# A change to a kernel

A Trainium2 kernel in raw Bass. Each change is traced through the code before it is run; then its result is given, and at the end why.

## The inputs

From the reference program:

~~~python
D_MODEL = 1024
BATCH = 1
SEQ = 512
DEPTH = 2
CTX_LEN = 256
GRID_W = 64
Q_BLOCK = 128
RET_CHUNK = 128
ROPE_BASE = 10000.0
NORM_EPS = 1e-6
N_MOD = 6
RET_HEADS = 4
RET_DK = 128
RET_DV = 256
RET_DECAY_START = 5.0
RET_BWD_OFFSET = 0.5
MLA_HEADS = 8
MLA_Q_RANK = 256
MLA_KV_RANK = 256
MLA_NOPE = 64
MLA_ROPE = 32
MLA_V = 128
GQA_HEADS = 8
GQA_KV_HEADS = 2
GQA_HD = 128
FFN_HIDDEN = ((8 * D_MODEL + 3 * 256 - 1) // (3 * 256)) * 256
RET_W = RET_HEADS * RET_DV
MLA_W = MLA_HEADS * MLA_V
GQA_W = GQA_HEADS * GQA_HD
N_BRANCH = 3
IN_SIZES = (
    RET_HEADS * RET_DK,
    RET_HEADS * RET_DK,
    RET_W,
    RET_W,
    MLA_Q_RANK,
    MLA_KV_RANK,
    MLA_ROPE,
    GQA_W,
    GQA_KV_HEADS * GQA_HD,
    GQA_KV_HEADS * GQA_HD,
    N_BRANCH * D_MODEL,
)
IN_DIM = sum(IN_SIZES)
kernel_name = 'hybrid_ret_mla_gqa_dit_trunk'
_drawn_inputs = setup_inputs
def setup_inputs(seed: int = 0) -> dict:
    key = jax.random.key(seed)
    ks = jax.random.split(key, 22)
    f32 = jnp.float32
    D = D_MODEL
    def normal(k, shape, s=1.0):
        return jax.random.normal(k, shape, f32) * s
    def dense(k, shape, fan_in, gain=1.0):
        return jax.random.normal(k, shape, f32) * (gain * fan_in ** -0.5)
    def norm_gain(k, shape):
        return 1.0 + 0.02 * jax.random.normal(k, shape, f32)
    return {
        'x': normal(ks[0], (BATCH, SEQ, D)),
        'c': normal(ks[1], (BATCH, D)),
        'ctx': normal(ks[2], (BATCH, CTX_LEN, D)),
        'c_ctx': normal(ks[3], (D,)),
        'w_mod': dense(ks[4], (DEPTH, D, N_MOD * D), D, 0.5),
        'b_mod': normal(ks[5], (DEPTH, N_MOD * D), 0.02),
        'g_mix': norm_gain(ks[6], (DEPTH, D)),
        'w_in': dense(ks[7], (DEPTH, D, IN_DIM), D),
        'g_mla_q': norm_gain(ks[8], (DEPTH, MLA_Q_RANK)),
        'g_mla_kv': norm_gain(ks[9], (DEPTH, MLA_KV_RANK)),
        'w_mla_qb': dense(ks[10], (DEPTH, MLA_Q_RANK, MLA_HEADS * (MLA_NOPE + MLA_ROPE)), MLA_Q_RANK),
        'w_mla_kvb': dense(ks[11], (DEPTH, MLA_KV_RANK, MLA_HEADS * (MLA_NOPE + MLA_V)), MLA_KV_RANK),
        'g_gqa_q': norm_gain(ks[12], (DEPTH, GQA_HD)),
        'g_gqa_k': norm_gain(ks[13], (DEPTH, GQA_HD)),
        'w_ret_o': dense(ks[14], (DEPTH, RET_W, D), RET_W),
        'w_mla_o': dense(ks[15], (DEPTH, MLA_W, D), MLA_W),
        'w_gqa_o': dense(ks[16], (DEPTH, GQA_W, D), GQA_W),
        'w_out': dense(ks[17], (DEPTH, D, D), D),
        'g_ffn': norm_gain(ks[18], (DEPTH, D)),
        'w_ffn_in': dense(ks[19], (DEPTH, D, 2 * FFN_HIDDEN), D),
        'w_ffn_out': dense(ks[20], (DEPTH, FFN_HIDDEN, D), FFN_HIDDEN),
        'g_final': norm_gain(ks[21], (D,)),
    }
def setup_inputs(seed=0):
    import zlib
    import numpy as np
    out = dict(_drawn_inputs(seed))
    spreads = {}
    factors = {'g_mix': 8.0,
     'g_mla_q': 8.0,
     'g_mla_kv': 8.0,
     'w_mla_qb': 2.944,
     'g_gqa_q': 8.0,
     'g_gqa_k': 8.0,
     'g_ffn': 6.684,
     'g_final': 2.743}
    for name, (base, spread) in spreads.items():
        noise = np.random.default_rng([zlib.crc32(name.encode()), seed]).standard_normal(out[name].shape)
        drawn = base * np.exp(spread * noise) if base else spread * noise
        out[name] = jnp.asarray(drawn.astype(out[name].dtype))
    for name, factor in factors.items():
        out[name] = (out[name] * factor).astype(out[name].dtype)
    return out
~~~

## The kernel

This version passes the check below. Parts that the changes do not touch are left out, as marked.

~~~python
from contextlib import ExitStack
import numpy as np
import concourse.bass as bass
from concourse import mybir
F32 = mybir.dt.float32
F32R = mybir.dt.float32r
ALU = mybir.AluOpType
ACT = mybir.ActivationFunctionType
AX = mybir.AxisListType
P = 128
D = 1024
LAT = 512
CTX = 256
TOK = LAT + CTX
DEPTH = 2
KT = D // P
# ... lines 17 to 19 left out
RET_HEADS, RET_DK, RET_DV = 4, 128, 256
MLA_HEADS, MLA_RANK, MLA_NOPE, MLA_ROPE, MLA_V = 8, 256, 64, 32, 128
MLA_QK = MLA_NOPE + MLA_ROPE
RKT = MLA_RANK // P
GQA_HEADS, GQA_KV, GQA_HD = 8, 2, 128
FFN = 2816
FT = FFN // P
GROUPS = [(0, 8), (8, 8), (16, 6)]
N_MOD = 6
EARLY = 2 * KT
CH = KT * P
O_RQ = 0
O_RK = O_RQ + RET_HEADS * RET_DK
# ... lines 33 to 35 left out
O_CKV = O_CQ + MLA_RANK
O_KR = O_CKV + MLA_RANK
O_GQ = O_KR + MLA_ROPE
O_GK = O_GQ + GQA_HEADS * GQA_HD
O_GV = O_GK + GQA_KV * GQA_HD
O_GATE = O_GV + GQA_KV * GQA_HD
G_LAYER = 2 * KT + 2 * RKT + 2
# ... lines 43 to 47 left out
def add(a, b, times=1):
# ... lines 49 to 51 left out
    return out
# ... lines 53 to 59 stand in the diff
    out = {name: nq for name in ("s_ready", "s_max", "s_nm", "s_exp")}
# ... lines 61 to 65 left out
    for part in parts:
# ... lines 67 to 70 left out
    def phase(kind, layer, turns, per, once=(), **args):
# ... lines 72 to 75 left out
    for layer in range(DEPTH):
        full = layer < DEPTH - 1
        nt = TOK if full else LAT
# ... lines 79 to 93 left out
        head = total({"chunk": 2, "free0": 3, "k_ready": 1}, PLAIN, PLAIN, ROPED)
# ... lines 95 to 138 left out
    def __init__(self, ph, i=0, end=False):
# ... lines 140 to 142 left out
    def v(self, name, k=0):
        per = self.per.get(name, 0)
        at = self.base.get(name, 0) + k
        return at + self.i * per if per else at
# ... lines 147 to 152 left out
        self.at, self.ka, self.nq, self.first = at, ka, nq, first
    def v(self, name, m):
        n = self.nq // 2 if name[0] == "y" else self.nq
        return self.at.v(name, self.ka * n + m + 1 + (0 if self.first else LAG.get(name, 0)))
# ... lines 157 to 166 left out
def build(nc, a):
    ctx = ExitStack()
    with ctx:
        def sb(name, shape, dt=F32):
            return ctx.enter_context(nc.sbuf_tensor(name, shape, dt))
        sems = {}
        def sem(name):
            if name not in sems:
                sems[name] = ctx.enter_context(nc.semaphore(name))
            return sems[name]
        at = (nc.sbuf_base + 31) // 32 * 32
# ... lines 178 to 180 left out
        at = (nc.sbuf_base + 31) // 32 * 32
# ... lines 182 to 186 left out
        kh, kl = sb("kh", [P, TOK], F32R), sb("kl", [P, TOK], F32R)
        qh, ql = sb("qh", [P, TOK], F32R), sb("ql", [P, TOK], F32R)
        q2h, q2l = sb("q2h", [P, TOK], F32R), sb("q2l", [P, TOK], F32R)
        vh, vl = sb("vh", [P, 2, TOK], F32R), sb("vl", [P, 2, TOK], F32R)
        tmp = sb("tmp", [P, 3, TOK])
        prob = sb("prob", [P, 4, TOK])
        pth, ptl = sb("pth", [P, 6, 2 * P], F32R), sb("ptl", [P, 6, 2 * P], F32R)
        rope = sb("rope", [P, 2, LAT])
        at = (nc.sbuf_base + 31) // 32 * 32
        fence = sb("fence", [P, DEC + 8])
        dec = nc.alloc_sbuf_tensor_at("dec", [P, DEC], F32, offset=at)
        k2h = nc.alloc_sbuf_tensor_at("k2h", [P, TOK], F32R, offset=at)
        k2l = nc.alloc_sbuf_tensor_at("k2l", [P, TOK], F32R, offset=at + 4 * TOK)
# ... lines 200 to 206 stand in the diff
        bmod = sb("bmod", [P, DEPTH, N_MOD * KT])
        cvec, csil = sb("cvec", [P, KT, 2]), sb("csil", [P, KT, 2])
# ... lines 209 to 214 left out
        ps = ctx.enter_context(nc.psum_tensor("ps", [P, 8 * LAT], F32))
        BANK = LAT
        def home(kind, i, k=0):
            def at(b):
# ... lines 219 to 221 left out
                return i + (n // 2 + GQA_HEADS // GQA_KV * (n % 2))
            return at
# ... lines 224 to 230 stand in the diff
        QSUM = TOK
        ROW = 5 * BANK
# ... lines 233 to 254 left out
        def _(act):
# ... lines 256 to 266 left out
                act.wait_ge(sem("v_stat"), at.v("v_stat", k + 1))
                act.activation(tmp[0:rows, 2, 0:nt], pair(AUX)[0:rows, 0:nt], ACT.Sqrt, bias=eps[0:rows, :],
                               scale=1.0 / n).then_inc(sem("v_std"), 1)
            def roped(at, kc, kv, kf, slot, dst, rows, r0, nt, scale=1.0, before=lambda: None):
                act.wait_ge(sem("product"), at.v("chunk", kc + 1))
                act.wait_ge(sem("v_lo"), at.v("v_lo", kv))
                act.activation(tmp[0:rows, 0, 0:nt], pair(slot)[0:rows, 0:nt], ACT.Copy,
                               scale=scale).then_inc(sem(f"free{slot}"), 1)
                before()
                act.wait_ge(sem("v_full"), at.v("v_full", kf + 1))
                act.activation(dst[r0:rows, 0:nt], tmp[r0:rows, 0, 0:nt], ACT.Copy).then_inc(sem("v_hi"), 1)
            def heads(ph):
                if ph["kind"].startswith("mla"):
                    return (lambda at, kp, par: mla_head(at, kp, par, ph["nt"])), lambda par: lambda n: MLA_QK ** -0.5
                return ((lambda at, kq, par: gqa_query(at, kq, par, ph["nt"], ph["layer"])),
                        lambda par: lambda n: qsc[:, par, n:n + 1])
# ... lines 283 to 307 left out
            def y_hi(c, b, home):
                col = 2 * P * (b % (c.nq // 2))
                act.wait_ge(sem("y_ready"), c.v("y_ready", b))
                act.activation(yh[:, bass.ds(home(b), 1), col:col + 2 * P], ps[:, OUTS:OUTS + 2 * P],
                               ACT.Copy).then_inc(sem("y_hi"), 1)
            def mla_head(at, kp, par, nt):
                def fill(n):
                    if n == 0:
# ... lines 316 to 326 stand in the diff
                            sem("e_hi"), 1)
                    if n == 3:
                        split(at, 2 * kp + 2)
                        plain(at, 2 * kp + 1, 0, vh[:, par, :])
                return fill
            def gqa_query(at, kq, par, nt, layer):
                col = layer * G_LAYER + 2 * KT + 2 * RKT
                def fill(n):
                    if n == 0:
                        split(at, kq + 1)
                    if n == 1:
                        act.wait_ge(sem("product"), at.v("chunk", kq + 1))
                        act.wait_ge(sem("v_lo"), at.v("v_lo", kq))
                        act.activation(tmp[:, 0, 0:nt], pair(0)[:, 0:nt], ACT.Copy, scale=gains[:, col:col + 1])
                        act.activation(tmp[:, 2, 0:nt], pair(0)[:, 0:nt], ACT.Square).then_inc(sem("free0"), 1)
                    if n == 3:
                        act.wait_ge(sem("v_stat"), at.v("v_stat", kq + 1))
                        act.activation(qsc[:, par, 0:nt // P], ps[:, QSUM:QSUM + nt // P], ACT.Sqrt,
                                       bias=eps[:, :], scale=1.0 / GQA_HD).then_inc(sem("v_std"), 1)
                        act.wait_ge(sem("v_full"), at.v("v_full", kq + 1))
                        act.activation(queries[par][0][:, 0:nt], tmp[:, 0, 0:nt], ACT.Copy).then_inc(
                            sem("v_hi"), 1)
                return fill
# ... lines 350 to 356 left out
            def root(at, n, nt):
                act.wait_ge(sem("sq_used"), at.v("sq_used", n))
                act.activation(tmp[:, 2, 0:nt], pair(AUX)[:, 0:nt], ACT.Sqrt, bias=eps[:, :],
                               scale=1.0 / D).then_inc(sem("n_std"), 1)
# ... lines 361 to 364 left out
                               ACT.Square).then_inc(sem("o_sq"), 1)
# ... lines 366 to 377 stand in the diff
                kind, layer, at, end = ph["kind"], ph["layer"], At(ph), At(ph, end=True)
# ... lines 379 to 406 left out
                elif kind == "mla_in":
                    if layer:
                        act.wait_ge(sem("x_out"), 16 * KT)
                    act.dma_start(rope[:, :, :], a["rope"][1]).then_inc(sem("tab_in"), 16)
                    for j, (nt_j, which) in enumerate(((TOK if layer < DEPTH - 1 else LAT, 0), (TOK, 1))):
# ... lines 412 to 415 left out
                                act.wait_ge(sem("v_lo"), at.v("v_lo", 2))
# ... lines 417 to 422 left out
                        for k in range(RKT):
                            act.wait_ge(sem("v_norm"), at.v("v_norm", 2 * j + k + 1))
                            act.activation(ranks[:, which, 0, k, 0:nt_j], tmp[:, k, 0:nt_j],
# ... lines 426 to 433 stand in the diff
                    fill = head(at, 0, 0)
# ... lines 435 to 446 left out
                    act.wait_ge(sem("free1"), at.v("free1"))
                    act.dma_start(rope[:, :, :], a["rope"][0]).then_inc(sem("tab_in"), 16)
# ... lines 449 to 451 left out
                        act.wait_ge(sem("v_lo"), at.v("v_lo", j))
                        act.activation(tmp[:, 0, :], pair(0)[:, :], ACT.Copy)
                        act.activation(tmp[:, 1, :], pair(0)[:, :], ACT.Square).then_inc(sem("free0"), 1)
                        split(at, 2 * j + 2)
                        act.wait_ge(sem("product"), at.v("chunk", 2 * j + 2))
                        act.activation(prob[:, 0, :], pair(1)[:, :], ACT.Copy).then_inc(sem("free1"), 1)
# ... lines 458 to 460 left out
                        act.wait_ge(sem("v_full"), at.v("v_full", j + 1))
                        act.activation(keys[j][0][:, :], tmp[:, 0, :], ACT.Copy).then_inc(sem("v_hi"), 1)
# ... lines 463 to 470 left out
                            act.wait_ge(sem("v_lo"), at.v("v_lo"))
                            act.wait_ge(sem("y_lo"), at.v("y_lo"))
                            act.wait_ge(sem("product"), t.v("chunk", c + 1))
                            act.wait_ge(sem("free1"), t.v("free1", k - 1))
                            act.activation(tmp[:, k, 0:nt], pair(0)[:, 0:nt],
                                           ACT.Sigmoid).then_inc(sem("free0"), 1)
# ... lines 477 to 480 left out
                    act.wait_ge(sem("free1"), at.v("free1"))
# ... lines 482 to 486 left out
                        act.wait_ge(sem("v_lo"), t.v("v_lo"))
# ... lines 488 to 494 left out
                        act.activation(tmp[:, 0, 0:nt], pair(0)[:, 0:nt], ACT.Copy).then_inc(sem("free0"), 1)
# ... lines 496 to 498 left out
                        act.wait_ge(sem("v_full"), t.v("v_full", 1))
                        act.activation(qh[:, 0:nt], tmp[:, 0, 0:nt], ACT.Copy).then_inc(sem("v_hi"), 1)
# ... lines 501 to 504 left out
                                act.wait_ge(sem("v_lo"), t.v("v_lo", 2))
# ... lines 506 to 523 left out
                        act.wait_ge(sem("v_stat"), t.v("v_stat", 1))
# ... lines 525 to 527 left out
                            act.wait_ge(sem("v_full"), t.v("v_full", 3 + e))
                            act.activation(yh[:, bass.ds(2 * i + e, 1), 0:nt], prob[:, e, 0:nt],
                                           ACT.Copy).then_inc(sem("v_hi"), 1)
# ... lines 531 to 569 left out
                            act.wait_ge(sem("free1"), t.v("free1", k - 1))
                            act.activation(tmp[:, k, 0:nt], pair(0)[:, 0:nt], ACT.Silu).then_inc(sem("free0"), 1)
                            split(t, 2 * k + 2)
                            act.wait_ge(sem("free1"), t.v("free1", k + 1))
# ... lines 574 to 581 left out
        def _(dve):
# ... lines 583 to 587 left out
            def plain(at, ke, slot, hi, lo, rows=P, nt=TOK):
                dve.wait_ge(sem("e_hi"), at.v("e_hi", ke + 1))
                dve.tensor_tensor(lo[0:rows, 0:nt], pair(slot)[0:rows, 0:nt], hi[0:rows, 0:nt].bitcast(F32),
                                  ALU.subtract).then_inc(sem(f"free{slot}"), 1)
            def rstd(at, k, nt):
# ... lines 593 to 612 stand in the diff
                for n in range(c.steps(last)):
                    if n < c.nq:
# ... lines 615 to 617 left out
                        dve.tensor_reduce(mx[:, n:n + 1], ps[:, s0:s0 + w], AX.X, ALU.max).then_inc(
# ... lines 619 to 641 left out
            def y_lo(c, b, home):
                dve.wait_ge(sem("y_hi"), c.v("y_hi", b))
                col = 2 * P * (b % (c.nq // 2))
                cols = slice(col, col + 2 * P)
# ... lines 646 to 667 stand in the diff
                    if n == 0:
# ... lines 669 to 678 stand in the diff
                        plain(at, 2 * kp + 1, 0, vh[:, par, :], vl[:, par, :])
                return fill
            def gqa_query(at, kq, par, nt):
                nq = nt // P
                def fill(n):
                    if n == 0:
# ... lines 685 to 693 stand in the diff
                        dve.wait_ge(sem("v_rstd"), at.v("v_rstd", kq + 1))
# ... lines 695 to 701 stand in the diff
                    return (lambda at, kp, par: mla_head(at, kp, par, ph["nt"])), lambda par: lambda n: MLA_QK ** -0.5
                return ((lambda at, kq, par: gqa_query(at, kq, par, ph["nt"])),
                        lambda par: lambda n: qsc[:, par, n:n + 1])
            def mod_add(at, km, layer, j):
                dve.wait_ge(sem("m_fold"), at.v("m_fold", km + 1))
                dve.tensor_tensor(mods[:, layer, bass.ds(j, 1), :], ps[:, FOLD[km % 2]:FOLD[km % 2] + 2].unsqueeze(1),
                                  bmod[:, layer, bass.ds(j, 1)].unsqueeze(2).to_broadcast([P, 1, 2]),
# ... lines 709 to 715 stand in the diff
            for ph in PHASES:
# ... lines 717 to 755 left out
                elif kind == "mla_in":
                    for j, nt_j in enumerate((TOK if layer < DEPTH - 1 else LAT, TOK)):
# ... lines 758 to 764 left out
                                                     op0=ALU.mult, op1=ALU.mult).then_inc(sem("v_norm"), 1)
                        for k in range(RKT):
                            dve.wait_ge(sem("v_norm"), at.v("v_norm", 2 * j + k + 1))
                            dve.wait_ge(sem("v_hi"), at.v("v_hi", 2 * j + k + 1))
                            dve.tensor_tensor(ranks[:, j, 1, k, 0:nt_j], tmp[:, k, 0:nt_j],
                                              ranks[:, j, 0, k, 0:nt_j].bitcast(F32), ALU.subtract).then_inc(
                                sem("v_lo"), 1)
                    split(at, 5)
# ... lines 773 to 780 stand in the diff
                elif kind in ("mla_first", "gqa_first"):
                    head, scale = heads(ph)
                    fill = head(at, 0, 0)
# ... lines 784 to 794 left out
                elif kind == "gqa_in":
                    tabs += 1
                    dve.wait_ge(sem("tab_in"), 16 * tabs)
                    for j in range(GQA_KV):
# ... lines 799 to 801 left out
                        col = g0 + 2 * KT + 2 * RKT + 1
                        dve.scalar_tensor_tensor(out=tmp[:, 0, :], in0=tmp[:, 0, :], scalar=gains[:, col:col + 1],
                                                 in1=tmp[:, 2, :], op0=ALU.mult, op1=ALU.mult).then_inc(
                            sem("v_norm"), 1)
                        dve.wait_ge(sem("vt_hi"), at.v("vt_hi", j + 1))
# ... lines 807 to 813 stand in the diff
                        for k in range(2):
# ... lines 815 to 817 left out
                            dve.wait_ge(sem("free0"), t.v("free0", k + 1))
                            dve.wait_ge(sem("product"), t.v("chunk", c + 2))
                            z = xz[:, bass.ds(2 * i + k, 1), 0:nt]
                            dve.tensor_tensor(z if ph["first"] else prob[:, k:k + 1, 0:nt],
                                              pair(1)[:, 0:nt].unsqueeze(1), tmp[:, k:k + 1, 0:nt],
                                              ALU.mult).then_inc(sem("free1"), 1)
                            if not ph["first"]:
                                dve.wait_ge(sem("free1"), t.v("free1", k + 1))
# ... lines 826 to 829 left out
                elif kind == "ret":
                    split(at, 1)
                    def turn(i, last=False):
# ... lines 833 to 836 left out
# ... lines 837 to 845 stand in the diff
                        for u in range(units):
                            w = LAT if u < 6 else CTX
# ... lines 848 to 866 left out
                                              ALU.mult).then_inc(sem("v_full"), 1)
                        for e in range(2):
                            dve.wait_ge(sem("v_full"), t.v("v_full", 3 + e))
                            dve.wait_ge(sem("v_hi"), t.v("v_hi", 3 + e))
                            dve.tensor_tensor(yl[:, bass.ds(2 * i + e, 1), 0:nt], prob[:, e:e + 1, 0:nt],
                                              yh[:, bass.ds(2 * i + e, 1), 0:nt].bitcast(F32),
                                              ALU.subtract).then_inc(sem("v_lo"), 1)
# ... lines 874 to 919 left out
                            dve.wait_ge(sem("free0"), t.v("free0", k + 1))
# ... lines 921 to 923 left out
                                              ALU.mult).then_inc(sem("free1"), 1)
# ... lines 925 to 932 left out
            def attend(at, ka, nt, first=False, last=False):
                c = Tiles(at, ka, nt // P, first)
                for n in range(c.nq + last):
                    m = n - 1
                    if c.has(m):
                        w = TOK if m % c.nq < 4 else CTX
                        col = m % c.nq
                        pool.wait_ge(sem("s_rinv"), c.v("s_rinv", m))
                        pool.tensor_tensor(prob[:, c.prob(m), 0:w], prob[:, c.prob(m), 0:w],
                                           ri[:, col:col + 1].to_broadcast([P, w]), ALU.mult).then_inc(
                            sem("s_pn"), 1)
# ... lines 944 to 995 left out
        def _(pe):
            def three(outs, lhs, rhs, start, stop):
                for n, (w, x) in enumerate(((0, 0), (0, 1), (1, 0))):
                    for out, cols in outs:
                        ins = pe.matmul(out, lhs[w], rhs[x](cols), start=start and n == 0, stop=stop and n == 2)
                return ins
            def project(at, kc, slot, kfree, mov, kts, nt, cut, rows=P, kt0=0, ktn=None, done=True, piece=False, late={}):
                s = at.slot(kc)
                if kfree is not None and (at.base.get(f"free{slot}", 0) + kfree > 0 or not isinstance(at.i, int)):
                    pe.wait_ge(sem(f"free{slot}"), at.v(f"free{slot}", kfree))
                pe.wait_ge(sem("w_lo"), at.v("chunk", kc + 1))
                for kt in range(kts):
                    g = kt0 + kt
                    if g in late:
                        pe.wait_ge(sem(late[g][0]), late[g][1])
                    outs = [(pair(slot)[0:rows, r0:r1], (r0, r1)) for r0, r1 in ranges(nt)]
                    ins = three(outs, [w[:, s, cut(kt if piece else g)] for w in (wh, wl)],
                                [lambda c, x=x: x(g, c) for x in mov], g == 0, g == (ktn or kts) - 1)
                if done:
                    ins.then_inc(sem("product"), 1)
                return ins
# ... lines 1017 to 1022 left out
            def stats(at, src, slots, nt, k):
                for n, x in enumerate(slots):
                    for r0, r1 in ranges(nt):
# ... lines 1026 to 1035 stand in the diff
                        if c.has(n - 2):
                            pe.wait_ge(sem("s_exp"), c.v("s_exp", n - 2))
# ... lines 1038 to 1045 stand in the diff
                            values(c, n - 3, par if n >= 3 else 1 - par)
# ... lines 1047 to 1080 left out
            def mla_head(at, kp, nt):
                c0 = 2 * kp
# ... lines 1083 to 1095 stand in the diff
                                        [w[:, s, kt * 256:kt * 256 + MLA_NOPE] for w in (wh, wl)],
                                        [lambda c, x=x: x(kt, c) for x in R[1]], kt == 0, kt == RKT - 1)
                        ins.then_inc(sem("k_ready"), 1)
                    if n == 3:
                        pe.wait_ge(sem("free0"), at.v("free0", 3 * kp + 2))
                        for tt in range(TOK // P):
                            for kt in range(RKT):
                                ins = three([(pair(0)[:, tt * P:(tt + 1) * P], None)],
                                            [x(kt, (tt * P, (tt + 1) * P)) for x in R[1]],
                                            [lambda c, w=w: w[:, s, kt * 256 + 64:kt * 256 + 192] for w in (wh, wl)],
                                            kt == 0, kt == RKT - 1)
                        ins.then_inc(sem("product"), 1)
                return fill
            def gqa_query(at, kq, nt):
                def fill(n):
                    if n < 2:
                        project(at, kq, 0, kq if n == 0 else None, H, KT // 2, nt, whole, kt0=n * KT // 2,
                                ktn=KT, done=n == 1)
                    if n == 2:
                        pe.wait_ge(sem("free0"), at.v("free0", kq + 1))
                        for j in range(nt // P):
# ... lines 1117 to 1132 stand in the diff
                nt, turns = ph.get("nt"), ph["turns"]
# ... lines 1134 to 1159 left out
                elif kind == "mla_in":
                    for j, nt_j in enumerate((TOK if layer < DEPTH - 1 else LAT, TOK)):
                        for k in range(RKT):
                            project(at, 2 * j + k, k, j, H, KT, nt_j, whole, late=normed(at))
# ... lines 1164 to 1200 stand in the diff
                        stats(at, tmp, (1,), TOK, j)
                        pe.wait_ge(sem("free1"), at.v("free1", j + 1))
                        for tt in range(TOK // P):
# ... lines 1204 to 1211 stand in the diff
                        for k in range(2):
# ... lines 1213 to 1215 left out
                            pe.wait_ge(sem("v_lo"), at.v("v_lo"))
# ... lines 1217 to 1220 left out
                elif kind == "ret":
                    units = 8 if nt > LAT else 6
                    with pe.Fori(0, turns) as i:
# ... lines 1224 to 1228 left out
                        pe.wait_ge(sem("v_lo"), t.v("v_lo"))
                        pe.wait_ge(sem("free1"), t.v("free1", 1))
                        for tt in range(TOK // P):
                            for e in range(2):
                                c0 = 5 * BANK + (2 * tt + e) * P
# ... lines 1234 to 1245 stand in the diff
                            pe.wait_ge(sem(f"free{e}"), t.v(f"free{e}", 3))
# ... lines 1247 to 1275 left out
                        ins.then_inc(sem("v_stat"), 1)
# ... lines 1277 to 1296 left out
                elif kind == "ffn":
                    with pe.Fori(0, turns) as i:
                        t = At(ph, i)
# ... lines 1300 to 1305 stand in the diff
    tok = np.arange(LAT)
    c, s = np.ones((P, LAT)), np.zeros((P, LAT))
# ... lines 1308 to 1324 stand in the diff
    for h in range(RET_HEADS):
# ... lines 1326 to 1331 left out
def stream_of(w):
    out = np.zeros((NCHUNK, P, CH), np.float32)
    n = 0
    def put(m, at=0, step=P):
        nonlocal n
# ... lines 1337 to 1353 stand in the diff
                put(col(O_GATE + branch * D, m))
# ... lines 1355 to 1371 stand in the diff
        for m in range(KT):
            put(w["w_out"][layer][:, m * P:(m + 1) * P])
        for g, (t0, tiles) in enumerate(GROUPS):
# ... lines 1375 to 1381 left out
def kernel(**inputs):
    import concourse.bacc as bacc
    from concourse.bass_utils import run_bass_kernel_spmd as run
# ... lines 1385 to 1391 stand in the diff
        "cvec": np.ascontiguousarray(np.stack([tiles(w["c"][0]), tiles(w["c_ctx"])], 2)),
        "bmod": np.ascontiguousarray(np.stack([tiles(b) for b in w["b_mod"]], 1)),
# ... lines 1394 to 1400 stand in the diff
            0, 3, 2, 1, 4).reshape(DEPTH * N_MOD * KT, P, CH)),
# ... lines 1402 to 1409 left out
~~~

## The check

Each version is built for the chip and then run in the instruction-level simulator with its race detector on. The run must end, and the outputs must be finite and agree with the reference within bounds. A version can fail by a data race, a semaphore race, a deadlock, NaN or inf, wrong values, a read of memory that it has not written, or a refusal by the build. The simulator fills memory that was never written with NaN and refuses most reads of bytes that still belong to an earlier tile. The race detector takes semaphore waits and drains, with what follows from them, as order. Queue order serves between TensorE's matmuls and transposes, except in the row-tile case below; on another engine it does not order a compute instruction's write after an earlier compute instruction's read, whatever the distance. It also counts as data races, when nothing orders them, two engines on one PSUM bank and 32-partition quadrant, reads included; two matmuls from different row tiles of one tiling mode into one bank and quadrant; and two Pool instructions in which different Q7 cores both read or both write the same 16 partitions, the cores being counted from each operand's start partition. A wait on an engine's compute instruction covers its earlier compute instructions. Most reads of SBUF or PSUM bytes last written under another tensor's name are refused, padding included.

## Change 1, to the kernel above

~~~diff
--- before.py
+++ after.py
@@ -53,7 +53,7 @@
 PLAIN = {"e_hi": 1}
 VECTOR = {"m_in": 1, "m_prod": 1, "m_row": 1, "m_fold": 1, "m_add": 1}
 VALUES = {"vt": 1, "vt_hi": 1, "vt_lo": 1}
-ROPED = {"v_perm": 1, "v_c": 1, "v_s": 1, "v_full": 1, "v_hi": 1, "v_lo": 1}
+ROPED = {"v_c": 1, "v_s": 2, "v_full": 1, "v_hi": 1, "v_lo": 1}
 NORMED = {"v_stat": 1, "v_std": 1, "v_rstd": 1, "v_norm": 1}
 LAG = {"s_rinv": 1, "s_pn": 1, "t_ready": 2, "t_hi": 2, "t_lo": 2, "y_ready": 2, "y_hi": 2, "y_lo": 2}
 def attention(nq, first=0, last=0):
@@ -200,7 +200,6 @@
         mraw = nc.alloc_sbuf_tensor_at("mraw", [P, CH], F32, offset=at)
         keys, queries = ((kh, kl), (k2h, k2l)), ((qh, ql), (q2h, q2l))
         prob_f = prob[:, :, :].rearrange("p a b -> p (a b)")
-        perm = sb("perm", [P, 2, P])
         ident, ones = sb("ident", [P, P]), sb("ones", [P, P])
         eps = sb("eps", [P, 1])
         gains = sb("gains", [P, NGAIN])
@@ -224,7 +223,6 @@
         def pair(slot):
             return ps[:, 2 * BANK * slot:2 * BANK * slot + TOK]
         AUX = 2
-        TURN = 0
         TRANS = 2 * BANK
         OUTS = TRANS + TOK
         SCORES = (4 * BANK, 6 * BANK)
@@ -316,11 +314,11 @@
                         split(at, 2 * kp + 1)
                         act.wait_ge(sem("product"), at.v("chunk", 2 * kp + 1))
                         act.wait_ge(sem("v_lo"), at.v("v_lo", kp))
-                        act.activation(tmp[0:MLA_QK, 0, 0:nt], pair(0)[0:MLA_QK, 0:nt], ACT.Copy).then_inc(
+                        act.activation(tmp[:, 0, 0:nt], pair(0)[:, 0:nt], ACT.Copy).then_inc(
                             sem("free0"), 1)
                     if n == 2:
                         act.wait_ge(sem("v_full"), at.v("v_full", kp + 1))
-                        act.activation(queries[par][0][0:MLA_QK, 0:nt], tmp[0:MLA_QK, 0, 0:nt],
+                        act.activation(queries[par][0][:, 0:nt], tmp[:, 0, 0:nt],
                                        ACT.Copy).then_inc(sem("v_hi"), 1)
                         act.wait_ge(sem("k_ready"), at.v("k_ready", kp + 1))
                         act.activation(keys[par][0][0:MLA_NOPE, :], pair(0)[0:MLA_NOPE, :], ACT.Copy).then_inc(
@@ -366,12 +364,12 @@
             def load_x(src, t):
                 act.dma_start(xz[:, t, :], src[t * P:(t + 1) * P, :]).then_inc(sem("x_in"), 16)
             act.dma_start(cvec[:, :, :], a["cvec"]).then_inc(sem("c_in"), 16)
-            for dst, name in ((gains[:, :], "gains"), (bmod[:, :, :], "bmod"), (perm[:, :, :], "perm"),
+            for dst, name in ((gains[:, :], "gains"), (bmod[:, :, :], "bmod"),
                               (ident[:, :], "ident")):
                 act.dma_start(dst, a[name]).then_inc(sem("const_in"), 16)
             act.wait_ge(sem("c_in"), 16)
             act.activation(csil[:, :, :], cvec[:, :, :], ACT.Silu).then_inc(sem("c_silu"), 1)
-            act.wait_ge(sem("const_in"), 64)
+            act.wait_ge(sem("const_in"), 48)
             act.wait_ge(sem("eps_set"), 1)
             split(At(PHASES[0]), 0)
             for ph in PHASES:
@@ -426,8 +424,8 @@
                                            ACT.Copy).then_inc(sem("v_hi"), 1)
                     split(at, 5)
                     split(at, 6)
-                    roped(at, 5, 4, 0, 0, kh, MLA_QK, MLA_NOPE, TOK)
-                    act.activation(k2h[MLA_NOPE:MLA_QK, :], tmp[MLA_NOPE:MLA_QK, 0, :], ACT.Copy).then_inc(
+                    roped(at, 5, 4, 0, 0, kh, P, MLA_NOPE, TOK)
+                    act.activation(k2h[MLA_NOPE:P, :], tmp[MLA_NOPE:P, 0, :], ACT.Copy).then_inc(
                         sem("v_hi"), 1)
                 elif kind in ("mla_first", "gqa_first"):
                     head, scale = heads(ph)
@@ -593,20 +591,13 @@
                 dve.wait_ge(sem("v_std"), at.v("v_std", k + 1))
                 dve.reciprocal(tmp[:, 2, 0:nt], tmp[:, 2, 0:nt]).then_inc(sem("v_rstd"), 1)
                 dve.wait_ge(sem("v_rstd"), at.v("v_rstd", k + 1))
-            def roped(at, kv, kp, slot, kfree, hi, lo, rows, r0, nt, bank=6 * BANK):
+            def roped(at, kv, kp, slot, kfree, hi, lo, r0, nt):
                 dve.wait_ge(sem(f"free{slot}"), at.v(f"free{slot}", kfree))
-                dve.tensor_tensor(tmp[0:rows, 1, 0:LAT], tmp[0:rows, 0, 0:LAT], rope[0:rows, 0, :],
-                                  ALU.mult).then_inc(sem("v_c"), 1)
-                dve.wait_ge(sem("v_perm"), at.v("v_perm", kp + 1))
-                dve.tensor_tensor(tmp[0:rows, 2, 0:LAT], ps[0:rows, bank:bank + LAT], rope[0:rows, 1, :],
-                                  ALU.mult).then_inc(sem("v_s"), 1)
-                dve.wait_ge(sem("v_c"), at.v("v_c", kp + 1))
-                dve.wait_ge(sem("v_s"), at.v("v_s", kp + 1))
-                dve.tensor_tensor(tmp[0:rows, 0, 0:LAT], tmp[0:rows, 1, 0:LAT], tmp[0:rows, 2, 0:LAT],
-                                  ALU.add).then_inc(sem("v_full"), 1)
+                cosine(at, r0)
+                sine(at, kp, r0)
                 dve.wait_ge(sem("v_full"), at.v("v_full", kv[1] + 1))
                 dve.wait_ge(sem("v_hi"), at.v("v_hi", kv[0] + 1))
-                dve.tensor_tensor(lo[r0:rows, 0:nt], tmp[r0:rows, 0, 0:nt], hi[r0:rows, 0:nt].bitcast(F32),
+                dve.tensor_tensor(lo[r0:P, 0:nt], tmp[r0:P, 0, 0:nt], hi[r0:P, 0:nt].bitcast(F32),
                                   ALU.subtract).then_inc(sem("v_lo"), 1)
             def attend(at, ka, nt, scale, home, fill=lambda n: None, first=False, last=False):
                 c = Tiles(at, ka, nt // P, first)
@@ -646,22 +637,23 @@
                 dve.tensor_tensor(yl[:, bass.ds(home(b), 1), cols], ps[:, OUTS:OUTS + 2 * P].unsqueeze(1),
                                   yh[:, bass.ds(home(b), 1), cols].bitcast(F32),
                                   ALU.subtract).then_inc(sem("y_lo"), 1)
-            def cosine(at, kv, rows):
-                dve.tensor_tensor(tmp[0:rows, 1, 0:LAT], tmp[0:rows, 0, 0:LAT], rope[0:rows, 0, :],
+            def cosine(at, r0):
+                dve.tensor_tensor(tmp[r0:P, 1, 0:LAT], tmp[r0:P, 0, 0:LAT], rope[r0:P, 0, :],
                                   ALU.mult).then_inc(sem("v_c"), 1)
-            def sine(at, kv, rows):
-                dve.wait_ge(sem("v_perm"), at.v("v_perm", kv + 1))
-                dve.tensor_tensor(tmp[0:rows, 2, 0:LAT], ps[0:rows, TURN:TURN + LAT], rope[0:rows, 1, :],
-                                  ALU.mult).then_inc(sem("v_s"), 1)
-                dve.wait_ge(sem("v_c"), at.v("v_c", kv + 1))
-                dve.wait_ge(sem("v_s"), at.v("v_s", kv + 1))
-                dve.tensor_tensor(tmp[0:rows, 0, 0:LAT], tmp[0:rows, 1, 0:LAT], tmp[0:rows, 2, 0:LAT],
+            def sine(at, kp, r0):
+                mid = (r0 + P) // 2
+                for src, dst in ((slice(r0, mid), slice(mid, P)), (slice(mid, P), slice(r0, mid))):
+                    dve.tensor_tensor(tmp[dst, 2, 0:LAT], tmp[src, 0, 0:LAT], rope[src, 1, :],
+                                      ALU.mult).then_inc(sem("v_s"), 1)
+                dve.wait_ge(sem("v_c"), at.v("v_c", kp + 1))
+                dve.wait_ge(sem("v_s"), at.v("v_s", 2 * kp + 2))
+                dve.tensor_tensor(tmp[r0:P, 0, 0:LAT], tmp[r0:P, 1, 0:LAT], tmp[r0:P, 2, 0:LAT],
                                   ALU.add).then_inc(sem("v_full"), 1)
-            def query_lo(at, kv, par, rows, nt):
+            def query_lo(at, kv, par, nt):
                 dve.wait_ge(sem("v_full"), at.v("v_full", kv + 1))
                 dve.wait_ge(sem("v_hi"), at.v("v_hi", kv + 1))
-                dve.tensor_tensor(queries[par][1][0:rows, 0:nt], tmp[0:rows, 0, 0:nt],
-                                  queries[par][0][0:rows, 0:nt].bitcast(F32), ALU.subtract).then_inc(
+                dve.tensor_tensor(queries[par][1][:, 0:nt], tmp[:, 0, 0:nt],
+                                  queries[par][0][:, 0:nt].bitcast(F32), ALU.subtract).then_inc(
                     sem("v_lo"), 1)
             def mla_head(at, kp, par, nt):
                 def fill(n):
@@ -669,10 +661,10 @@
                         split(at, 2 * kp + 1)
                     if n == 1:
                         dve.wait_ge(sem("free0"), at.v("free0", 3 * kp + 1))
-                        cosine(at, kp, MLA_QK)
-                        sine(at, kp, MLA_QK)
+                        cosine(at, MLA_NOPE)
+                        sine(at, kp, MLA_NOPE)
                     if n == 2:
-                        query_lo(at, kp, par, MLA_QK, nt)
+                        query_lo(at, kp, par, nt)
                         plain(at, 2 * kp, 0, *keys[par], rows=MLA_NOPE)
                     if n == 3:
                         split(at, 2 * kp + 2)
@@ -685,9 +677,10 @@
                         split(at, kq + 1)
                     if n == 1:
                         dve.wait_ge(sem("free0"), at.v("free0", kq + 1))
-                        cosine(at, kq, P)
+                        cosine(at, 0)
                     if n == 2:
-                        sine(at, kq, P)
+                        dve.wait_ge(sem("v_stat"), at.v("v_stat", kq + 1))
+                        sine(at, kq, 0)
                     if n == 3:
                         dve.wait_ge(sem("v_std"), at.v("v_std", kq + 1))
                         dve.reciprocal(qsc[:, par, 0:nq], qsc[:, par, 0:nq]).then_inc(sem("v_rstd"), 1)
@@ -695,7 +688,7 @@
                         dve.tensor_scalar(qsc[:, par, 0:nq], qsc[:, par, 0:nq], GQA_HD ** -0.5, None,
                                           ALU.mult).then_inc(sem("v_norm"), 1)
                         dve.wait_ge(sem("v_norm"), at.v("v_norm", kq + 1))
-                        query_lo(at, kq, par, P, nt)
+                        query_lo(at, kq, par, nt)
                 return fill
             def heads(ph):
                 if ph["kind"].startswith("mla"):
@@ -709,7 +702,7 @@
                                   ALU.add).then_inc(sem("m_add"), 1)
             dve.memset(ones[:, :], 1.0).then_inc(sem("ones_set"), 1)
             dve.memset(eps[:, :], EPS).then_inc(sem("eps_set"), 1)
-            dve.wait_ge(sem("const_in"), 64)
+            dve.wait_ge(sem("const_in"), 48)
             split(At(PHASES[0]), 0)
             x_loads = 1
             tabs = 0
@@ -773,8 +766,8 @@
                     split(at, 6)
                     tabs += 1
                     dve.wait_ge(sem("tab_in"), 16 * tabs)
-                    roped(at, (4, 0), 0, 0, 3, kh, kl, MLA_QK, MLA_NOPE, TOK)
-                    rows = slice(MLA_NOPE, MLA_QK)
+                    roped(at, (4, 0), 0, 0, 3, kh, kl, MLA_NOPE, TOK)
+                    rows = slice(MLA_NOPE, P)
                     dve.wait_ge(sem("v_hi"), at.v("v_hi", 6))
                     dve.tensor_tensor(k2l[rows, :], tmp[rows, 0, :], k2h[rows, :].bitcast(F32),
                                       ALU.subtract).then_inc(sem("v_lo"), 1)
@@ -807,7 +800,7 @@
                         dve.tensor_tensor(vl[:, j, :], pair(1)[:, :], vh[:, j, :].bitcast(F32),
                                           ALU.subtract).then_inc(sem("vt_lo"), 1)
                         dve.wait_ge(sem("v_norm"), at.v("v_norm", j + 1))
-                        roped(at, (j, j), j, 0, j + 1, *keys[j], P, 0, TOK)
+                        roped(at, (j, j), j, 0, j + 1, *keys[j], 0, TOK)
                 elif kind == "merge":
                     with dve.Fori(0, turns) as i:
                         t = At(ph, i)
@@ -837,9 +830,9 @@
                         dve.tensor_tensor(vl_f[:, :], ps[:, 5 * BANK:8 * BANK], vh_f[:, :].bitcast(F32),
                                           ALU.subtract).then_inc(sem("vt_lo"), 1)
                         split(t, 4)
-                        roped(t, (0, 0), 0, 0, 2, qh, ql, P, 0, nt, 4 * BANK)
+                        roped(t, (0, 0), 0, 0, 2, qh, ql, 0, nt)
                         split(t, 5)
-                        roped(t, (1, 1), 1, 1, 2, kh, kl, P, 0, TOK, 4 * BANK)
+                        roped(t, (1, 1), 1, 1, 2, kh, kl, 0, TOK)
                         split(t, 6)
                         units = 8 if nt > LAT else 6
                         dve.wait_ge(sem("dec_in"), t.v("dec", 1) * 16)
@@ -1026,10 +1019,7 @@
                         ins = pe.matmul(pair(AUX)[:, r0:r1], ones[:, :], src[:, x, r0:r1], start=n == 0,
                                         stop=n == len(slots) - 1)
                 ins.then_inc(sem("v_stat"), 1)
-            def rotate(which, rows, bank=6 * BANK):
-                pe.matmul(ps[0:rows, bank:bank + LAT], perm[0:rows, which, 0:rows], tmp[0:rows, 0, 0:LAT],
-                          start=True, stop=True).then_inc(sem("v_perm"), 1)
-            def attend(at, ka, par, nt, rows, fill=lambda n: None, first=False, last=False):
+            def attend(at, ka, par, nt, fill=lambda n: None, first=False, last=False):
                 c = Tiles(at, ka, nt // P, first)
                 for n in range(c.steps(last)):
                     if n < c.nq:
@@ -1038,8 +1028,8 @@
                         s0 = SCORES[n % 2]
                         spans = [(s0, (0, LAT)), (s0 + LAT, (LAT, TOK))] if n < 4 else [(s0, (LAT, TOK))]
                         outs = [(ps[:, o:o + x[1] - x[0]], x) for o, x in spans]
-                        three(outs, [q[0:rows, n * P:(n + 1) * P] for q in queries[par]],
-                              [lambda x, k=k: k[0:rows, x[0]:x[1]] for k in keys[par]], True, True).then_inc(
+                        three(outs, [q[:, n * P:(n + 1) * P] for q in queries[par]],
+                              [lambda x, k=k: k[:, x[0]:x[1]] for k in keys[par]], True, True).then_inc(
                             sem("s_ready"), 1)
                     if n % 2 == 0:
                         if c.has(n - 3):
@@ -1083,13 +1073,9 @@
                 def fill(n):
                     s = at.slot(c0 + 1)
                     if n == 0:
-                        project(at, c0, 0, 3 * kp, R[0], RKT, nt,
-                                lambda kt: slice(kt * P, kt * P + MLA_QK), rows=MLA_QK)
-                    if n == 1:
+                        project(at, c0, 0, 3 * kp, R[0], RKT, nt, whole)
+                    if n == 2:
                         pe.wait_ge(sem("free0"), at.v("free0", 3 * kp + 1))
-                        rotate(1, MLA_QK, TURN)
-                    if n == 2:
-                        pe.wait_ge(sem("v_s"), at.v("v_s", kp + 1))
                         pe.wait_ge(sem("w_lo"), at.v("chunk", c0 + 2))
                         for kt in range(RKT):
                             ins = three([(pair(0)[0:MLA_NOPE, r0:r1], (r0, r1)) for r0, r1 in ranges(TOK)],
@@ -1117,16 +1103,13 @@
                             ins = pe.matmul(ps[:, QSUM + j:QSUM + j + 1], tmp[:, 2, j * P:(j + 1) * P],
                                             ones[:, 0:1], start=True, stop=True)
                         ins.then_inc(sem("v_stat"), 1)
-                        rotate(0, P, TURN)
-                    if n == 3:
-                        pe.wait_ge(sem("v_s"), at.v("v_s", kq + 1))
                 return fill
             def heads(ph):
                 if ph["kind"].startswith("mla"):
-                    return (lambda at, kp: mla_head(at, kp, ph["nt"])), MLA_QK
-                return (lambda at, kq: gqa_query(at, kq, ph["nt"])), P
+                    return lambda at, kp: mla_head(at, kp, ph["nt"])
+                return lambda at, kq: gqa_query(at, kq, ph["nt"])
             pe.wait_ge(sem("c_silu"), 1)
-            pe.wait_ge(sem("const_in"), 64)
+            pe.wait_ge(sem("const_in"), 48)
             pe.wait_ge(sem("ones_set"), 1)
             for ph in PHASES:
                 kind, layer, at = ph["kind"], ph["layer"], At(ph)
@@ -1164,37 +1147,32 @@
                         for k in range(RKT):
                             pe.wait_ge(sem(f"free{k}"), at.v(f"free{k}", j + 1))
                         stats(at, prob, (0, 1), nt_j, j)
-                    cut = lambda kt: slice(kt * P, kt * P + MLA_QK)
-                    project(at, 4, 0, 2, H, KT // 2, TOK, cut, rows=MLA_QK, ktn=KT, piece=True)
-                    project(at, 5, 0, None, H, KT // 2, TOK, cut, rows=MLA_QK, kt0=KT // 2, ktn=KT, piece=True)
-                    pe.wait_ge(sem("free0"), at.v("free0", 3))
-                    rotate(1, MLA_QK)
+                    project(at, 4, 0, 2, H, KT // 2, TOK, whole, ktn=KT, piece=True)
+                    project(at, 5, 0, None, H, KT // 2, TOK, whole, kt0=KT // 2, ktn=KT, piece=True)
                 elif kind in ("mla_first", "gqa_first"):
-                    head, rows = heads(ph)
+                    head = heads(ph)
                     pe.wait_ge(sem("v_lo"), at.v("v_lo"))
                     fill = head(at, 0)
                     for n in range(4):
                         fill(n)
                     pe.wait_ge(sem("v_lo"), at.v("v_lo", 1))
-                    attend(at, 0, 0, nt, rows, head(at, 1), first=True)
+                    attend(at, 0, 0, nt, head(at, 1), first=True)
                 elif kind in ("mla", "gqa"):
-                    head, rows = heads(ph)
+                    head = heads(ph)
                     with pe.Fori(0, turns) as i:
                         t = At(ph, i)
                         for k in range(2):
                             pe.wait_ge(sem("v_lo"), t.v("v_lo", k))
-                            attend(t, k, 1 - k, nt, rows, head(t, k))
+                            attend(t, k, 1 - k, nt, head(t, k))
                 elif kind in ("mla_last", "gqa_last"):
                     pe.wait_ge(sem("v_lo"), at.v("v_lo"))
                     pe.wait_ge(sem("free0"), at.v("free0"))
-                    attend(at, 0, 1, nt, heads(ph)[1], last=True)
+                    attend(at, 0, 1, nt, last=True)
                 elif kind == "gqa_in":
                     pe.wait_ge(sem("m_add"), at.v("m_add"))
                     for j in range(GQA_KV):
                         project(at, 2 * j, 0, j, H, KT, TOK, whole)
                         if j:
-                            pe.wait_ge(sem("v_norm"), at.v("v_norm", j))
-                            rotate(0, P)
                             pe.wait_ge(sem("vt_lo"), at.v("vt_lo", j))
                         project(at, 2 * j + 1, 1, j, H, KT, TOK, whole)
                         pe.wait_ge(sem("free0"), at.v("free0", j + 1))
@@ -1204,8 +1182,6 @@
                             ins = pe.transpose(pair(1)[:, tt * P:(tt + 1) * P], prob[:, 0, tt * P:(tt + 1) * P],
                                                ident[:, :])
                         ins.then_inc(sem("vt"), 1)
-                    pe.wait_ge(sem("v_norm"), at.v("v_norm", GQA_KV))
-                    rotate(0, P)
                 elif kind == "merge":
                     with pe.Fori(0, turns) as i:
                         t = At(ph, i)
@@ -1234,12 +1210,7 @@
                                 ins = pe.transpose(ps[:, c0:c0 + P], prob[:, e, tt * P:(tt + 1) * P], ident[:, :])
                         ins.then_inc(sem("vt"), 1)
                         project(t, 3, 1, 1, H, KT, TOK, whole)
-                        pe.wait_ge(sem("free0"), t.v("free0", 2))
-                        rotate(0, P, 4 * BANK)
                         project(t, 4, 0, 2, H, KT, nt, whole)
-                        pe.wait_ge(sem("free1"), t.v("free1", 2))
-                        pe.wait_ge(sem("v_s"), t.v("v_s", 1))
-                        rotate(0, P, 4 * BANK)
                         project(t, 5, 1, 2, H, KT, nt, whole)
                         pe.wait_ge(sem("v_lo"), t.v("v_lo", 2))
                         for e in range(2):
@@ -1300,6 +1271,9 @@
                         for k in range(2):
                             for j in range(2):
                                 project(t, 2 * k + j, j, k, H, KT, nt, whole, late=normed(at))
+def halves(dim):
+    q = dim // 4
+    return [np.r_[h * q:(h + 1) * q, (2 + h) * q:(3 + h) * q] for h in range(2)]
 def rope_table(dim, lead):
     half = dim // 4
     inv = (ROPE_BASE ** (-np.arange(half) / half)).astype(np.float32)
@@ -1308,17 +1282,10 @@
     for part, pos in enumerate((tok // GRID_W, tok % GRID_W)):
         ang = (inv[:, None] * pos[None, :].astype(np.float32)).astype(np.float64)
         for h in range(2):
-            rows = slice(lead + (2 * part + h) * half, lead + (2 * part + h + 1) * half)
-            c[rows], s[rows] = np.cos(ang), np.sin(ang)
+            r0 = lead + h * (P - lead) // 2 + part * half
+            c[r0:r0 + half] = np.cos(ang)
+            s[r0:r0 + half] = np.sin(ang) * (1 - 2 * h)
     return np.stack([c, s], 1).astype(np.float32)
-def perm_table(dim, lead):
-    half = dim // 4
-    m = np.zeros((P, P), np.float32)
-    for part in range(2):
-        for r in range(half):
-            lo, hi = lead + 2 * part * half + r, lead + (2 * part + 1) * half + r
-            m[hi, lo], m[lo, hi] = -1.0, 1.0
-    return m
 def decay_table():
     out = np.zeros((RET_HEADS, P, DEC), np.float64)
     p = np.arange(P)[:, None]
@@ -1337,17 +1304,25 @@
         kt, cols = m.shape[0] // P, m.shape[1]
         out[n].reshape(P, CH // step, step)[:, :kt, at:at + cols] = m.reshape(kt, P, cols).transpose(1, 0, 2)
         n += 1
+    def split_rope(m, lead):
+        wide = np.zeros((m.shape[0], P), np.float32)
+        wide[:, :lead] = m[:, :lead]
+        for h, cols in enumerate(halves(m.shape[1] - lead)):
+            r0 = lead + h * (P - lead) // 2
+            wide[:, r0:r0 + len(cols)] = m[:, lead + cols]
+        return wide
     for layer in range(DEPTH):
         win = w["w_in"][layer]
         col = lambda o, k=0, c=P: win[:, o + k * P:o + k * P + c]
         for o in (O_CQ, O_CKV):
             for k in range(RKT):
                 put(col(o, k))
+        kr = split_rope(np.pad(col(O_KR, 0, MLA_ROPE), ((0, 0), (MLA_NOPE, 0))), MLA_NOPE)
         for k in range(2):
-            put(col(O_KR, 0, MLA_ROPE)[k * D // 2:(k + 1) * D // 2], at=MLA_NOPE)
+            put(kr[k * D // 2:(k + 1) * D // 2])
         for h in range(MLA_HEADS):
             step = MLA_NOPE + MLA_V
-            put(w["w_mla_qb"][layer][:, h * MLA_QK:(h + 1) * MLA_QK])
+            put(split_rope(w["w_mla_qb"][layer][:, h * MLA_QK:(h + 1) * MLA_QK], MLA_NOPE))
             put(w["w_mla_kvb"][layer][:, h * step:(h + 1) * step], step=256)
         def merge(branch, name):
             for m in range(KT):
@@ -1355,17 +1330,17 @@
                 put(w[name][layer][:, m * P:(m + 1) * P])
         merge(1, "w_mla_o")
         for kv in range(GQA_KV):
-            put(col(O_GK, kv))
+            put(split_rope(col(O_GK, kv), 0))
             put(col(O_GV, kv))
         for h in range(GQA_HEADS // GQA_KV):
             for kv in range(GQA_KV):
-                put(col(O_GQ, kv * (GQA_HEADS // GQA_KV) + h))
+                put(split_rope(col(O_GQ, kv * (GQA_HEADS // GQA_KV) + h), 0))
         merge(2, "w_gqa_o")
         for h in range(RET_HEADS):
             for e in range(2):
                 put(col(O_RV, 2 * h + e))
-            put(col(O_RQ, h))
-            put(col(O_RK, h))
+            put(split_rope(col(O_RQ, h), 0))
+            put(split_rope(col(O_RK, h), 0))
             for e in range(2):
                 put(col(O_RG, 2 * h + e))
         merge(0, "w_ret_o")
@@ -1385,7 +1360,8 @@
     w = {name: np.asarray(x) for name, x in inputs.items()}
     def tiles(v):
         return v.reshape(-1, P).T
-    gains = [tiles(w[name][layer]) for layer in range(DEPTH)
+    order = {name: np.concatenate(halves(GQA_HD)) for name in ("g_gqa_q", "g_gqa_k")}
+    gains = [tiles(w[name][layer][order[name]] if name in order else w[name][layer]) for layer in range(DEPTH)
              for name in ("g_mix", "g_ffn", "g_mla_q", "g_mla_kv", "g_gqa_q", "g_gqa_k")] + [tiles(w["g_final"])]
     arrays = {
         "xT": np.ascontiguousarray(np.concatenate([w["x"][0], w["ctx"][0]], 0).T),
@@ -1394,7 +1370,6 @@
         "gains": np.ascontiguousarray(np.concatenate(gains, 1)),
         "stream": stream_of(w),
         "rope": np.stack([rope_table(RET_DK, 0), rope_table(MLA_ROPE, MLA_NOPE)]),
-        "perm": np.ascontiguousarray(np.stack([perm_table(RET_DK, 0), perm_table(MLA_ROPE, MLA_NOPE)], 1)),
         "ident": np.eye(P, dtype=np.float32),
         "dec": decay_table(),
         "wmod": np.ascontiguousarray(w["w_mod"].reshape(DEPTH, KT, P, N_MOD * KT, P).transpose(
~~~

### Trace

1. The diff, in order.
   - `ROPED` drops `v_perm` and sets `v_s` to 2.
   - SBUF tensor `perm` and constant `TURN` go.
   - ACT `mla_head` copies all 128 rows. One constant DMA goes and `const_in` becomes 48. `kh`/`k2h` take rows 64:128.
   - DVE `roped`, `cosine`, `sine` work on rows `r0:P`, with the sine product crossing partitions, and `query_lo` on all 128 rows. `gqa_query` gains a `v_stat` wait.
   - PE loses `rotate` and its waits in `mla_head`, `gqa_query`, `mla_in`, `gqa_in` and `ret`. Attention contracts 128 rows.
   - Host: `halves`, a reordered `rope_table`, `split_rope`, reordered GQA gains, no `perm` array.

2. Counts. The DMAs left are gains, bmod and ident: 3 × 16 = 48, as all three printed waits say. `sine` increments `v_s` twice per call and waits for `2 * kp + 2`: call 0 gives 2, call 1 gives 4, from a base that `ROPED` now advances by 2. In `ret`, kp = 0 and 1 give 2 and 4. `v_c` stays one per call. No printed line still waits on `v_perm`, and the PE waits on `v_s` are all removed. The counts agree.

3. Are the cross-partition operands legal? `tmp[dst, 2, 0:LAT]` is written from `tmp[src, 0, ...]` and `rope[src, 1, ...]`. With r0 = 64, mid = 96: inputs 64:96 to output 96:128, then the reverse, 32 partitions each. With r0 = 0, mid = 64: 0:64 to 64:128 and back. Both inputs start in one quadrant, so the Trainium skill's VectorE hazard, which concerns two SBUF inputs starting in different quadrants, has no such instruction here. The output carries its own start partition. The add reads slots 1 and 2 from one `r0`. These operands are legal.

4. Is the rotation the same? For dim 128, q = 32, so `halves` gives [0:32, 64:96] and [32:64, 96:128]. The table puts part 0 at 0 or 64 and part 1 at 32 or 96, which matches. At h = 0 the sine is positive and its product lands on the h = 1 rows: hi·cos + lo·sin. At h = 1 it is negative and lands on lo: lo·cos − hi·sin. The deleted permutation had `m[hi, lo] = -1` and `m[lo, hi] = 1`, the same formula. For MLA, dim 32, q = 8: the halves start at 64 and 96, parts at +0 and +8, filling 64:80 and 96:112. `split_rope` puts 16 columns at 64 and 16 at 96. The values agree.

5. Padding rows 80:96 and 112:128. `wide` starts at zero, so the projections give 0 there. The table defaults are cos 1, sin 0, so the sum is 0. `project(at, c0, 0, 3 * kp, R[0], RKT, nt, whole)` writes all 128 PSUM rows, ACT copies all 128, and `queries[par]` hi and lo are written over all 128. Keys get 0:64 from the `k_ready` copy and `plain`, and 64:128 from `roped` plus the `k2h`/`k2l` lines. `k2h` overlays `dec`, but rows 96:128 are now written under `k2h` itself. No unwritten or foreign bytes reach the 128-row score matmul. Columns 512:768 of `tmp` keep the copied value, as context tokens need.

6. Host packing. The query block `[256, 128]` fits `step=P`. `kr` is `[1024, 128]`, cut into two of 512 rows, so kt = 4, matching `piece=True` with `KT // 2`. The first 64 columns are zero, and only rows 64: of that result are used. GQA and retention permute q and k alike, so dot products are unchanged, and both GQA gains use the same order. This closes.

7. Could `sine` overwrite `tmp[:, 2]` while PE still reads it in `gqa_query`? PE reads `tmp[:, 2, ...]` for `QSUM` and then increments `v_stat`. The old `v_perm` covered that because `rotate` followed. The new `dve.wait_ge(sem("v_stat"), at.v("v_stat", kq + 1))` stands before `sine`: head 0 waits for base + 1, head 1 for base + 2. `cosine` writes only slot 1 before it. Closed by that line.

8. Slot 2 elsewhere. In `gqa_in` the gain multiply reads slot 2, and `v_norm` is waited before `roped`. In `mla_in` the last readers end in `v_norm`, and ACT's copy waits for `v_lo` 4 before `free0` 3 releases DVE. Between successive heads the previous add is covered by `v_full` in `query_lo`. The in-place write of slot 0 comes after both `v_s` increments and `v_c`, so it does not rest on queue order.

9. PE in `mla_head` n = 2 used to wait for `v_s` because DVE read bank 0. DVE now reads only SBUF, and the last reader of `pair(0)` is ACT's copy, giving `free0` 3kp + 1, which PE now waits for at n = 2. Head 0: 1 before the k part, 2 before v (`plain`), and head 1's projection waits for 3. No access to banks 0-1 is left open.

10. In `gqa_query`, is the `QSUM` read (column 768, bank 1) ordered before the next projection into bank 1? ACT's Sqrt precedes its `v_hi`. DVE's `query_lo` waits for `v_hi` and gives `v_lo`, and PE waits for `v_lo` before the next `attend` with its fill. The removed `v_s` wait was not what ordered this.

11. Did `v_perm` order PE's old reads of `queries[par]` against new writes? The scores that read that parity belong to the previous `attend`. The head's projection is issued after them, and ACT waits for its `product`. The checker's rule that a wait on a compute instruction covers earlier compute instructions of that engine holds those reads, and DVE inherits it through `free0` and `v_hi`. Key writes follow `k_ready`.

12. `ret` and `gqa_in`. In `ret`, `project(t, 4, 0, 2, ...)` waits for `free0` 2 and `project(t, 5, 1, 2, ...)` for `free1` 2, so the deleted `free0` and `free1` waits were duplicates. Bank 4 loses both its rotate writer and its DVE reader. In `gqa_in` the second stats into `AUX` waits for `free0` 2. ACT increments that after its first Sqrt in program order and after `v_lo` 1. `mla_in` ends with `free0` 3, which the first head's `kfree` of 0 waits for in the next phase.

13. Deadlock? DVE's rope now needs only ACT's copy, plus `v_stat` in GQA. PE issues that after `free0`, which ACT gives without needing `v_full`. PE waits only on earlier producers, so no cycle appears. Some slot-release lines in `split` and the Pool code are left out; the diff does not alter them.

14. Weighing: the riskiest new access is the sine write into `tmp[:, 2]` beside the PE statistics read, closed by the new `v_stat` wait. The cross-partition outputs have equal input starts, and padding is written as zeros. No fault was found, so the forecast is that the version passes.

Verdict before the run: it passes the check (chance of passing: 88 in 100).

### Result

The version passed the check. It also gave the right result on a Trainium2 chip.

## Why change 1 passed

A near version failed with a data race:

~~~text
RaceCondition: Single-core race (core 0)
READ(tmp) without proper synchronization with prior op WRITE(tmp) which is DVE instruction #395, but this READ is only synchronized with DVE instructions through #392.
Prior Instruction I-4103 : DVE TensorTensor out=[dt.float32@tmp_set+148992:[[2304, 64], [1, 512]]] in=[dt.float32@tmp_set:[[2304, 64], [1, 512]], dt.float32@rope_set+512:[[1024, 64], [1, 512]]] op=AluOpType.mult  update:S[v_s]++1
[cut]
~~~

From that version to this one:

~~~diff
--- before.py
+++ after.py
@@ -680,4 +680,5 @@
                         cosine(at, 0)
                     if n == 2:
+                        dve.wait_ge(sem("v_stat"), at.v("v_stat", kq + 1))
                         sine(at, kq, 0)
                     if n == 3:
~~~

The weakest place is `tmp[:, 2]` in `gqa_query`. ACT squares the query into it and gives `free0`. PE then sums it with `pe.matmul(ps[:, QSUM + j:QSUM + j + 1], tmp[:, 2, j * P:(j + 1) * P], ...)`, while DVE's `sine` overwrites columns 0:512 of the same slot.

In the kernel before the change, `rotate(0, P, TURN)` followed those matmuls on PE, and `sine` waited for its `v_perm`, which covered PE's earlier reads. The change deletes the rotation and that wait. The line that replaces it is `dve.wait_ge(sem("v_stat"), at.v("v_stat", kq + 1))`, because the statistics matmuls increment `v_stat`.

The near version differs only by lacking that line, so DVE and PE both start from `free0`. Its message names a DVE multiply that updates `v_s` and writes at 148992 = 64 × 2304 + 1536: rows 64:128, slot 2. That is the first product of `sine` with `r0` = 0. The read of `tmp` was ordered only through DVE instruction #392, not #395. The message as printed does not name the reader; it is likely the `QSUM` matmul.

The deciding rule comes from the check and the message: two engines' accesses to the same bytes, at least one of them a write, need a semaphore path. The chip run of this version gave the right result; the near version on a chip is not run.

The trace in hindsight. The forecast was right. Step 7 decided it: it found the slot 2 read on PE, saw that `v_perm` had covered it, and closed it with the new `v_stat` wait, base + 1 for head 0 and base + 2 for head 1. Step 12's claim about ACT's first Sqrt in `gqa_in` rests on left-out lines, and step 13 leaves `split` and the Pool code unseen. The pass settles both for the simulator's run, together with the padding rows of step 5 and the rotation signs of step 4.

To carry over. When a change deletes a matmul whose semaphore another engine waited on, list the earlier TensorE reads that the wait also covered, and check that each later overwrite of those bytes still waits for the last of them to complete.
